# A change to a kernel

A Trainium2 kernel in raw Bass. Each change is traced through the code before it is run; then its result is given, and at the end why.

## The inputs

From the reference program:

~~~python
D_MODEL = 2048
BATCH = 1
SEQ = 256
DEPTH = 1
DEC_BATCH = 8
DEC_SEQ = 4
PAST_LEN = 256
PAGE_SIZE = 128
A_WIDTH = D_MODEL
A_GROUPS = 8
A_GROUP_DIM = A_WIDTH // A_GROUPS
CHUNK = 128
N_HEADS = 16
KV_HEADS = 4
HEAD_DIM = 128
Q_PER_KV = N_HEADS // KV_HEADS
ROPE_DIM = HEAD_DIM // 4
ROPE_THETA = 500000.0
CMP_BLOCK = 32
SLC_BLOCK = 64
CMP_PER_SLC = SLC_BLOCK // CMP_BLOCK
N_SELECT = 8
WINDOW = 512
Q_BLOCK = 128
SCALE = HEAD_DIM ** -0.5
N_GROUPS = 4
EXPERTS_PER_GROUP = 8
N_EXPERTS = N_GROUPS * EXPERTS_PER_GROUP
TOP_K_IN_GROUP = 2
EXPERT_DIM = 256
EPS = 1e-6
NEG = -1e30
FORCE_BONUS = 1e4
Q_COLS = N_HEADS * HEAD_DIM
KV_COLS = KV_HEADS * HEAD_DIM
IN_COLS = 2 * A_WIDTH + Q_COLS + 6 * KV_COLS + 3 * N_HEADS + 2 * D_MODEL
kernel_name = 'hybrid_gmlp_nsa_hmoe_step'
~~~

The reference program's inputs, by name, type and shape:

~~~text
x_prompt: float32 [1, 256, 2048]
x_sample: float32 [8, 4, 2048]
cache_k_cmp: float32 [1, 20, 128, 4, 128]
cache_v_cmp: float32 [1, 20, 128, 4, 128]
cache_k_slc: float32 [1, 20, 128, 4, 128]
cache_v_slc: float32 [1, 20, 128, 4, 128]
state_k_win: float32 [1, 8, 256, 4, 128]
state_v_win: float32 [1, 8, 256, 4, 128]
page_table: int32 [8, 2]
g_mix: float32 [1, 2048]
w_in: float32 [1, 2048, 13360]
a_ln_g: float32 [1, 2048]
a_ln_b: float32 [1, 2048]
a_w_s: float32 [1, 8, 128, 128]
a_b_s: float32 [1, 8, 128]
cmp_pe_k: float32 [1, 32, 128]
cmp_w1_k: float32 [1, 32, 128, 128]
cmp_w2_k: float32 [1, 128, 128]
cmp_pe_v: float32 [1, 32, 128]
cmp_w1_v: float32 [1, 32, 128, 128]
cmp_w2_v: float32 [1, 128, 128]
w_pa: float32 [1, 2048, 2048]
w_pb: float32 [1, 2048, 2048]
w_o: float32 [1, 2048, 2048]
g_ffn: float32 [1, 2048]
w_rg: float32 [1, 2048, 4]
b_rg: float32 [1, 4]
w_re: float32 [1, 2048, 32]
b_re: float32 [1, 32]
w_gate: float32 [1, 32, 2048, 256]
w_up: float32 [1, 32, 2048, 256]
w_down: float32 [1, 32, 256, 2048]
g_final: float32 [2048]
~~~

## The kernel

This version passes the check below. Parts that the changes do not touch are left out, as marked.

~~~python
from contextlib import ExitStack
import numpy as np
import concourse.bass as bass
from concourse import mybir
F32 = mybir.dt.float32
F32R = mybir.dt.float32r
I32 = mybir.dt.int32
U32 = mybir.dt.uint32
ALU = mybir.AluOpType
ACT = mybir.ActivationFunctionType
AX_X = mybir.AxisListType.X
ds = bass.ds
P = 128
D = 2048
KT = D // P
SEQ, DB, DT = 256, 8, 4
NS = DB * DT
TOK = SEQ + NS
ROWS = (P, P, NS)
NH, KVH, GQ, HD = 16, 4, 4, 128
RD, HALF = 32, 16
PAST = 256
PAGES = DB * PAST // P
CB = 32
NSEQ = DB + 1
NCB = PAST // CB
SCALE = float(HD) ** -0.5
EPS = 1e-6
NEG = -1e30
AG = 8
NG, EPG = 4, 8
NE = NG * EPG
ED = 256
CAP = 64
MAXCH = -(-TOK // CAP)
NOVF = 2 * TOK // CAP
NITEM = NE + NOVF
NOWHERE = 1 << 20
# ... lines 39 to 50 left out
def constants():
    f = np.float32
    c = np.zeros((P, CW), f)
    def put(name, a):
        o, w = CONSTS[name]
        a = np.asarray(a, f).reshape(a.shape[0], -1)
        c[:a.shape[0], o:o + w] = a
    r = np.arange(P)
    put("ident", np.eye(P))
    put("before", (r[:, None] < r[None, :]))
# ... lines 61 to 67 stand in the diff
    row_t = np.arange(NH * DT) % DT
    k = np.arange(NS)
    put("smask", np.where((k // DT)[None, None] == np.arange(DB)[None, :, None],
                          np.where((k % DT)[None, None] <= row_t[:, None, None], 0, NEG), NEG))
# ... lines 72 to 84 left out
    put("iota32", np.tile(np.arange(NE), (P, 1)))
    put("base32", np.tile(np.arange(NE) * CAP, (P, 1)))
    put("iota8", np.tile(np.arange(8), (P, 1)))
    put("ovf_no", np.tile(np.repeat(np.arange(NOVF), NE), (P, 1)))
# ... lines 89 to 92 left out
def bcast(ap, shape):
    return ap.broadcast_to(shape)
class Chain:
    def __init__(self, eng, sem):
        self.eng, self.sem, self.n, self.lead = eng, sem, 0, None
    def value(self):
        return self.n if self.lead is None else self.lead + self.n
    def link(self, ins):
        ins.then_inc(self.sem, 1)
        self.n += 1
        self.eng.wait_ge(self.sem, self.value())
def apart(eng, sem, value, passed):
    if not (isinstance(value, int) and value <= 0):
        eng.wait_ge(sem, value)
        eng.sem_inc(passed, 1)
def loop(eng, chain, count, body, last=False):
    start = chain.n if chain else 0
    body(0)
    if chain:
        per = chain.n - start
        chain.n = start
    with eng.Fori(1, count - last) as i:
        if chain and per:
            chain.lead = i * per
        body(i)
    if chain:
        assert chain.n == start + per
        chain.lead = None
        chain.n = start + per * (count - last)
    if last:
        body(count - 1)
def after(eng, sem, value):
    if not (isinstance(value, int) and value <= 0):
        eng.wait_ge(sem, value)
# ... lines 127 to 129 left out
def build(nc, a, outs, cap_debug=None):
    (y_prompt, y_sample, o_kcp, o_vcp, o_ksp, o_vsp, o_kwp, o_vwp,
     o_kcs, o_vcs, o_kss, o_vss, o_kws, o_vws, o_vchunk) = outs
    with ExitStack() as ctx:
        def sb(name, shape, dt=F32):
            return ctx.enter_context(nc.sbuf_tensor(name, shape, dt))
# ... lines 136 to 139 left out
        slot_d = nc.dram_tensor("slot_d", (NITEM * CAP, 2), I32, kind="Internal").ap()
# ... lines 141 to 151 left out
        qT = mem[:, Q0:Q0 + KT * TOK].rearrange("p (k t) -> p k t", k=KT)
        v_tok = mem[:, U0:U0 + 3 * D].rearrange("p (t c) -> p t c", t=3)
        uT = mem[:, U0 + 3 * D:K0].rearrange("p (k t) -> p k t", k=KT)
        kv = mem[:, K0:W0].rearrange("p (t c) -> p t c", t=3)
# ... lines 156 to 159 left out
        vx = mem[:, U0 + 4096:U0 + 8192].rearrange("p (b t c) -> p b t c", b=2, t=4)
# ... lines 161 to 189 left out
        kT = sb("kT", [P, 2, KVH, TOK])
        hidcT = sb("hidcT", [P, 2, NSEQ * KVH * NCB])
        kcT = sb("kcT", [P, NSEQ * KVH * NCB])
# ... lines 193 to 196 left out
        gbr = sb("gbr", [P, 3, NH, 3])
        gsm = sb("gsm", [NH * DT, DB, 3])
        att = xt[:].rearrange("p t d -> p (t d)")
        page_rows = att[:, 0:1024].rearrange("p (b c) -> p b c", b=2)
        rtmp = att[:, 1024:1024 + 48 * HALF].rearrange("p (k c) -> p k c", k=4)
# ... lines 202 to 210 stand in the diff
        hidc_st = att[:, 5472:5472 + KVH * NCB]
# ... lines 212 to 218 stand in the diff
        hid = kT[:].rearrange("p b h t -> p (b h t)")[0:CAP, KT * CAP + ED:KT * CAP + 2 * ED]
        hidT = sb("hidT", [P, 2, 2 * CAP + P - CAP], F32R)
        sig = kT[:].rearrange("p b h t -> p (b h t)")[:, 0:4 * TOK].rearrange("p (a c t) -> p a c t", a=2, c=2)
        wbr = att[:, 4096:4096 + KT * 48].rearrange("p (k c) -> p k c", k=KT)
        wr = sb("wr", [P, KT, NG + NE])
        rb = sb("rb", [P, NG + NE])
        lg = sb("lg", [P, 3, NG + NE])
        g8 = sb("g8", [P, 3, 8])
        mx8 = sb("mx8", [P, 3, 8])
# ... lines 228 to 242 stand in the diff
        ovf_cmp = kT[:].rearrange("p b h t -> p (b h t)")[:, 0:NOVF * NE].rearrange("p (o e) -> p o e", o=NOVF)
# ... lines 244 to 250 stand in the diff
            o, w = CONSTS[name]
# ... lines 252 to 257 stand in the diff
                  "stores_a stores_g stores_s "
                  "w_in0 w_in1 w_in2 w_in3 w_used "
                  "act_chain dve_chain pe_passed dve_passed pool_passed sp_passed "
                  "squares rstd_sq normed tp_full tp_free "
# ... lines 262 to 268 stand in the diff
                  "ids_ready slots_rdy xg_in xt_done xgh_done xgT_ready hg_done hid_done ht_done hidTh_done hidT_ready "
                  "y_act y_dve y_out piece_in0 piece_in1 piece_in2 piece_in3 piece_in4 piece_in5 hi_done lo_done piece_used "
                  "idx_ready out_idx_ready g_ffn_in o_idx o_xg o_w o_xt o_xgh o_xgT o_hg o_hid o_ht o_hidTh o_hidT o_hi o_lo o_used o_ya o_free o_yout "
                  "x2_done fin_sq fin_ready init_done dve_init kxT_full").split():
# ... lines 273 to 291 left out
        def _(sp):
            def load_x():
                for t in range(2):
                    sp.dma_start(xt[:, t, :], a["x_prompt"][0, t * P:(t + 1) * P, :]).then_inc(s.x_in, 16)
                sp.dma_start(xt[0:NS, 2, :], a["x_sample"].rearrange("b t d -> (b t) d")).then_inc(s.x_in, 16)
            load_x()
            def load(it, u, src, col):
# ... lines 299 to 301 left out
                sp.dma_start(ring[:, u], src[:, 8 * h:8 * h + 8, ds(col, 256)]).then_inc(w_sems[u], 16)
            def stream(first, count, src, col0):
                def body(it):
                    for u in range(4):
                        load(it, u, src, (it - first) * 512 + (col0 + 256 * (u // 2)))
# ... lines 307 to 328 left out
            def load_piece(e, q, done):
                if q < 4:
                    st = staging[q].rearrange("p (k c) -> p k c", k=4)
# ... lines 332 to 341 left out
            def experts(j):
                for b in range(2):
                    e = j * 2 + b
                    for q in range(6):
                        last = isinstance(e, int) and e == NE - 1
# ... lines 347 to 369 left out
            for t in range(3):
                sp.wait_ge(s.fin_ready, t + 1)
                dst = y_prompt[0, t * P:(t + 1) * P, :] if t < 2 else y_sample.rearrange("b t d -> (b t) d")
                sp.dma_start(dst, fin[t][0:ROWS[t]]).then_inc(s.stores_s, 16)
            sp.wait_ge(s.stores_s, 48)
            sp.wait_ge(s.stores_a, 16 * N_STORES_A)
# ... lines 376 to 385 stand in the diff
            pool.wait_ge(s.normed, 3)
            for n, cache in enumerate(("cache_k_cmp", "cache_v_cmp")):
                rows = a[cache].rearrange("l n t h d -> t (l n) (h d)")
# ... lines 389 to 401 left out
            def sequences(i):
                for b in range(2):
                    apart(pool, s.kxT_full, i * 8 + 4 * (b - 1), s.pool_passed)
                    apart(pool, s.tpv_done, i * 2 + (b - 1), s.pool_passed)
                    for u in range(2):
                        page = pool.value_load(ptab[0:1, ds(i * 4 + (2 * b + u), 1)], min_val=0, max_val=a["cache_k_slc"].shape[1] - 1)
                        pool.dma_start(kx[:, b, u], ks[:, ds(page, 1)].rearrange("p a c -> p (a c)")).then_inc(kvx_sems[b], 16)
                        pool.dma_start(vx[:, b, u], vs[:, ds(page, 1)].rearrange("p a c -> p (a c)")).then_inc(kvx_sems[b], 16)
                    pool.dma_start(kx[:, b, 2:4], kw[:, ds(i * 2 + b, 1)].rearrange("p a u c -> p (a u) c")).then_inc(kvx_sems[b], 16)
                    pool.dma_start(vx[:, b, 2:4], vw[:, ds(i * 2 + b, 1)].rearrange("p a u c -> p (a u) c")).then_inc(kvx_sems[b], 16)
            loop(pool, None, DB // 2, sequences)
            pool.wait_ge(s.tpv_done, DB)
# ... lines 414 to 417 left out
            for b in range(DB):
                r = slice(DT * b, DT * b + DT)
                pool.dma_start(wss_raw[r, :, r], a["a_w_s"][0, :, 0:DT, 0:DT].rearrange("g i j -> i g j")).then_inc(s.ws_in, 16)
            for t in range(2):
                pool.dma_start(sbias[:, :, t * P:(t + 1) * P], a["a_b_s"][0].partition_broadcast(P)).then_inc(s.ln_in, 16)
            for b in range(DB):
                pool.dma_start(sbias[:, :, SEQ + DT * b:SEQ + DT * b + DT], a["a_b_s"][0, :, 0:DT].partition_broadcast(P)).then_inc(s.ln_in, 16)
            pool.dma_start(ln_g, a["a_ln_g"][0].partition_broadcast(P)).then_inc(s.ln_in, 16)
            pool.dma_start(ln_b, a["a_ln_b"][0].partition_broadcast(P)).then_inc(s.ln_in, 16)
            pool.wait_ge(s.ws_in, 16 * (1 + DB))
            nc.gpsimd.affine_select(out=ws_raw, in_=ws_raw, compare_op=ALU.is_ge, fill=0.0, base=0,
                                    pattern=[[0, AG], [-1, P]], channel_multiplier=1).then_inc(s.ws_masked, 1)
            nc.gpsimd.affine_select(out=wss_raw, in_=wss_raw, compare_op=ALU.is_ge, fill=0.0, base=0,
                                    pattern=[[0, AG], [-1, NS]], channel_multiplier=1).then_inc(s.ws_masked, 1)
# ... lines 432 to 486 left out
        def _(act):
            ch = Chain(act, s.act_chain)
            A = nc.scalar.activation
# ... lines 490 to 500 left out
            def sum_squares(which, t, wait_sem, value):
# ... lines 502 to 504 left out
                A(squares_at[which][0:ROWS[t]], xt[0:ROWS[t], t, :], ACT.Square, accum_out=ss[0:ROWS[t], t:t + 1]).then_inc(s.squares, 1)
# ... lines 506 to 510 left out
            A(rstd[:], ss[:], ACT.Sqrt, bias=epsb[:, 0:1], scale=1.0 / D).then_inc(s.rstd_sq, 1)
            act.wait_ge(s.normed, 3)
            act.dma_start(wbr, w_view[:, :, C_BR:C_BR + 48]).then_inc(s.wbr_in, 16)
            def kv_even(i):
                act.wait_ge(s.w_used, chunk_done(i, 0))
                nc.scalar.copy(kv[:, 0:2, ds(i * 512, 256)], ps[:, 0:2, 0:256])
                nc.scalar.copy(kv[0:NS, 2, ds(i * 512, 256)], ps[0:NS, 2, 0:256]).then_inc(s.kv_ev_act, 1)
# ... lines 518 to 520 left out
            for t in range(3):
                r = ROWS[t]
                for c, src in enumerate((1, 2, 0)):
                    A(gbr[0:r, t, :, c], ps[0:r, 6, t * 48:(t + 1) * 48].rearrange("p (h c) -> p h c", c=3)[:, :, src], ACT.Sigmoid).then_inc(s.br_done, 1)
            act.wait_ge(s.roped, 1)
            for br, (op, os) in enumerate(((o_kcp, o_kcs), (o_vcp, o_vcs), (o_ksp, o_kss), (o_vsp, o_vss), (o_kwp, None), (o_vwp, None))):
                act.dma_start(op[0, 0].rearrange("(t p) h d -> p t (h d)", p=P), kv[:, 0:2, br * KVC:(br + 1) * KVC]).then_inc(s.stores_a, 16)
                if os is not None:
                    act.dma_start(os[0].rearrange("b t h d -> (b t) (h d)"), kv[0:NS, 2, br * KVC:(br + 1) * KVC]).then_inc(s.stores_a, 16)
                else:
                    dst = (o_kws, o_vws)[br - 4]
                    for b in range(DB):
                        act.dma_start(dst[0, b, PAST - DT:PAST].rearrange("t h d -> t (h d)"),
                                      kv[b * DT:(b + 1) * DT, 2, br * KVC:(br + 1) * KVC]).then_inc(s.stores_a, 16)
            act.wait_ge(s.gates_done, 1)
            act.dma_start(gate_d, gbr[0:NS, 2].rearrange("p h c -> p (h c)")).then_inc(s.gate_out, 16)
            act.wait_ge(s.gate_out, 16)
            for h in range(NH):
                act.dma_start(gsm[h * DT:(h + 1) * DT], gate_d.rearrange("(b t) (h c) -> t b h c", t=DT, c=3)[:, :, h, :]).then_inc(s.gate_in, 16)
            for n in range(2):
# ... lines 541 to 543 left out
                src = ps[:, n, 0:288].rearrange("p (s g h k) -> p s g h k", s=NSEQ, g=2, h=KVH)
                dst = hidcT[:, n].rearrange("p (s h g k) -> p s g h k", s=NSEQ, g=2, h=KVH)
                A(dst[:, :, 0], src[:, :, 0], ACT.Gelu_apprx_tanh)
                A(dst[:, :, 1], src[:, :, 1], ACT.Gelu_apprx_tanh).then_inc(s.cmp_hid, 1)
            def q_even(i):
# ... lines 549 to 574 stand in the diff
                    for h in (0, 2):
                        act.wait_ge(s.kxT_full, n * 4 + (h + 1))
# ... lines 577 to 587 stand in the diff
                    act.wait_ge(s.w_used, chunk_done(i + IT_V, b))
                    A(v_tok[:, 0:2, ds(i * 512 + b * 256, 256)], ps[:, 3 * b:3 * b + 2, 0:256], ACT.Gelu_apprx_tanh)
                    A(v_tok[0:NS, 2, ds(i * 512 + b * 256, 256)], ps[0:NS, 3 * b + 2, 0:256], ACT.Gelu_apprx_tanh).then_inc(s.v_ev, 1)
            loop(act, None, V_IT, v_act)
            act.wait_ge(s.rstd_sq, 2)
            A(rstd[:], mv[:, :, 1], ACT.Sqrt, bias=epsb[:, 0:1]).then_inc(s.rstd_sq, 1)
            act.wait_ge(s.v_ready, 1)
            act.dma_start(o_vchunk[0].rearrange("b t c -> (b t) c"), v_tok[0:NS, 2, :]).then_inc(s.stores_a, 16)
            def u_act(i):
                for b in range(2):
                    act.wait_ge(s.w_used, chunk_done(i + IT_U, b))
                    A(uT[:, ds(i * 4 + 2 * b, 2), :], ps[:, 3 * b:3 * b + 2, 0:TOK], ACT.Gelu_apprx_tanh).then_inc(s.u_ev, 1)
            loop(act, None, U_IT, u_act)
            def m_act(c):
                for half in range(2):
# ... lines 603 to 605 left out
                    A(sig[:, half], ps[:, 0:2, 0:TOK], ACT.Sigmoid).then_inc(s.m_ev_act, 1)
# ... lines 607 to 610 left out
            A(rstd[:], ss[:], ACT.Sqrt, bias=epsb[:, 0:1], scale=1.0 / D).then_inc(s.rstd_sq, 1)
# ... lines 612 to 615 left out
            for t in range(3):
                A(g8[:, t, 0:NG], lg[:, t, 0:NG], ACT.Exp, bias=rs[:, 0, t:t + 1], accum_out=rs[:, 1, t:t + 1]).then_inc(s.lg_done, 1)
            act.wait_ge(s.zsq, 2)
            A(rs[:, 3], rs[:, 2], ACT.Exp).then_inc(s.lg_done, 1)
            def round_weights(slot, q, arrived, n, done):
                act.wait_ge(arrived, n)
                nc.scalar.copy(split[slot][:, 0], staging[q]).then_inc(done, 1)
# ... lines 623 to 630 left out
            def rows_hi(b, full, n, done):
                act.wait_ge(full, n)
                nc.scalar.copy(xgT[b][:, 0, 0:KT * CAP].rearrange("p (n c) -> p n c", n=2), ps[:, 0:2, 0:8 * CAP]).then_inc(done, 1)
            def hidT_hi(bank, full, n, done):
                act.wait_ge(full, n)
                nc.scalar.copy(hidT[:, 0, 0:2 * CAP], ps[:, bank, 0:2 * CAP]).then_inc(done, 1)
# ... lines 637 to 651 left out
            def item(j):
                for b in range(2):
                    e = j * 2 + b
                    first = isinstance(e, int) and e == 0
# ... lines 656 to 691 left out
        def _(dve):
            ch = Chain(dve, s.dve_chain)
# ... lines 694 to 703 left out
            def evac(out, in_, gain=None):
                dve.wait_ge(s.tp_full, tp[0] + 1)
                bank = 6 + tp[0] % 2
                src = in_(ps[:, bank])
# ... lines 708 to 759 left out
            dve.sem_inc(s.roped, 1)
            dve.wait_ge(s.br_done, 9)
            link(V.tensor_tensor(gbr[:, :, :, 2], gbr[:, :, :, 2], bcast(c_("anyvalid").unsqueeze(2), [P, 3, NH]), ALU.mult))
            dve.sem_inc(s.gates_done, 1)
# ... lines 764 to 768 left out
            dve.sem_inc(s.kT_ready, 1)
            for n in range(2):
# ... lines 771 to 773 left out
                def pages(i, n=n, pe_b=pe_b):
                    for b in range(2):
                        dve.wait_ge(s.page_T, n * PAGES + (i * 2 + (b + 1)))
                        V.tensor_tensor(rowsT[:, ds(i * 1024 + b * 512, 512)].rearrange("p (a j) -> p a j", j=CB),
                                        ps[:, 6 + b].rearrange("p (a j) -> p a j", j=CB), pe_b, ALU.add).then_inc(s.page_ev, 1)
                loop(dve, ch, PAGES // 2, pages)
                for t in range(2):
                    dve.wait_ge(s.tp_full, tp[0] + 1)
                    V.tensor_tensor(rowsT[:, (16 + t) * 512:(17 + t) * 512].rearrange("p (a j) -> p a j", j=CB),
                                    ps[:, 6 + tp[0] % 2].rearrange("p (a j) -> p a j", j=CB), pe_b, ALU.add).then_inc(s.tp_free, 1)
                    tp[0] += 1
                if n == 0:
                    dve.wait_ge(s.kc_full, 1)
                    V.tensor_copy(kcT[:], ps[:, 2, 0:288]).then_inc(s.kc_ready, 1)
                else:
                    dve.wait_ge(s.vc_full, 1)
                    V.tensor_copy(vc_st, ps[0:NCB, 3]).then_inc(s.vc_ready, 1)
            def q_odd(i):
                dve.wait_ge(s.w_used, chunk_done(i + IT_Q, 1))
                V.tensor_copy(qT[:, ds(i * 4 + 2, 2), :], ps[:, 3:5, 0:TOK]).then_inc(s.q_ev_dve, 1)
# ... lines 794 to 798 left out
            def rope_q(i):
                dve.wait_ge(s.rot_full, i + 1)
                q4 = qT[0:RD, ds(i * 4, 4), :]
                part = scr2[0:RD].rearrange("p (h t) -> p h t", h=4)
                V.tensor_tensor(q4, q4, cosb, ALU.mult)
                link(V.tensor_tensor(part, ps[0:RD, 0:4, 0:TOK], sinb, ALU.mult))
                dve.sem_inc(s.rot_done, 1)
                link(V.tensor_tensor(q4, q4, part, ALU.add))
            loop(dve, ch, 4, rope_q)
# ... lines 808 to 875 stand in the diff
            def sample(i):
                for b in range(2):
                    n = i * 2 + b
                    st = stt[0:64, 0]
# ... lines 880 to 882 left out
                    link(V.tensor_copy(hidc_st, hidcT[:, 1, ds(n * (KVH * NCB), KVH * NCB)]))
                    dve.sem_inc(s.qp_ready, 1)
                    for h in (1, 3):
# ... lines 886 to 910 stand in the diff
            for half in range(2):
                evac(wsT[:, 4 * half:4 * half + 4, :], lambda p: p.rearrange("p (g i) -> p g i", g=4))
            evac(wssT, lambda p: p[0:NS, 0:256].rearrange("p (g i) -> p g i", g=AG))
# ... lines 914 to 921 left out
            dve.sem_inc(s.rstd_sq, 1)
            dve.wait_ge(s.rstd_sq, 3)
            link(V.reciprocal(rstd[:], rstd[:]))
            dve.wait_ge(s.ln_in, 16 * (4 + DB))
# ... lines 926 to 931 left out
            dve.sem_inc(s.v_ready, 1)
            dve.wait_ge(s.u_ev, 2 * U_IT)
            for k in range(KT):
# ... lines 935 to 937 left out
                V.tensor_tensor(uT[:, k, :], uT[:, k, :], t_, ALU.mult).then_inc(s.sp_done, 1)
            def merge(c):
                for half in range(2):
# ... lines 941 to 944 left out
                    if half == 0:
                        link(V.tensor_tensor(m2, ps[:, 3:5, 0:TOK], sig[:, 0], ALU.mult))
                        dve.sem_inc(s.m_ev_dve, 1)
                    else:
                        link(V.tensor_tensor(sig[:, 1], ps[:, 3:5, 0:TOK], sig[:, 1], ALU.mult))
                        link(V.tensor_tensor(m2, m2, sig[:, 1], ALU.add))
                        dve.sem_inc(s.m_ev_dve, 1)
# ... lines 952 to 1112 left out
        def _(pe):
            M = nc.tensor.matmul
            T = nc.tensor.transpose
# ... lines 1116 to 1185 left out
            for n in range(2):
# ... lines 1187 to 1207 left out
                if n == 0:
                    M(ps[:, 2, 0:288], w2[:, 0], hidcT[:, 0], start=True, stop=True).then_inc(s.kc_full, 1)
# ... lines 1210 to 1216 left out
            def q_(i):
# ... lines 1218 to 1223 left out
            def rot(i):
                after(pe, s.rot_done, i)
                for h in range(4):
                    ins = M(ps[0:RD, h, 0:TOK], c_("swap"), qT[:, ds(i * 4 + h, 1), :].rearrange("p a t -> p (a t)"), start=True, stop=True)
# ... lines 1228 to 1271 stand in the diff
                    pe.wait_ge(kvx_sems[b], i * 96 + 96)
                    for h in range(KVH):
                        if h < 2:
                            after(pe, (s.kx_ev_a, s.kx_ev_d)[h], n * 2)
# ... lines 1276 to 1289 left out
                            ins = M(ps[0:64, w, 256:288], qpad[:, h * 64:(h + 1) * 64], kT[:, w, h, SEQ:TOK], start=(h == 0), stop=(h == KVH - 1))
                    for h in range(KVH):
                        ins = M(ps[0:64, 0, 288:296], qpad[:, h * 64:(h + 1) * 64], kcT[:, ds(n * (KVH * NCB) + h * NCB, NCB)], start=(h == 0), stop=(h == KVH - 1))
                    ins.then_inc(s.t_full, 1)
# ... lines 1294 to 1302 stand in the diff
                    for h in range(KVH):
                        out = ps[:, 4, h * 16:(h + 1) * 16]
# ... lines 1305 to 1314 stand in the diff
            def v_(i):
                for b in range(2):
                    if not (isinstance(i, int)):
                        pe.wait_ge(s.v_ev, i * 2 + (b - 1))
# ... lines 1319 to 1334 left out
            for k in range(KT):
# ... lines 1336 to 1339 left out
                M(ps[:, k % 2, SEQ:TOK], v_tok[0:NS, 2, k * P:(k + 1) * P], wssT[:, g, :], start=True, stop=True).then_inc(s.sp_full, 1)
# ... lines 1341 to 1411 left out
            def item(j):
                for b in range(2):
                    e = j * 2 + b
                    last = isinstance(e, int) and e == NE - 1
# ... lines 1416 to 1466 left out
~~~

## The check

Each version is built for the chip and then run in the instruction-level simulator with its race detector on. The run must end, and the outputs must be finite and agree with the reference within bounds. A version can fail by a data race, a semaphore race, a deadlock, NaN or inf, wrong values, a read of memory that it has not written, or a refusal by the build. The simulator fills memory that was never written with NaN and refuses most reads of bytes that still belong to an earlier tile.

## Change 1, to the kernel above

~~~diff
--- before.py
+++ after.py
@@ -61,7 +61,8 @@
     put("ones", np.ones((P, P)))
     put("pmask", np.concatenate([np.zeros((P, P)), np.where(r[None, :] <= r[:, None], 0, NEG)], 1))
     ends = (np.arange(NCB) + 1) * CB - 1
-    put("cmask", np.stack([np.where(ends[None] <= (r + q * P)[:, None], 0, NEG) for q in range(2)], 1))
+    put("cmask", np.stack([np.where((ends[None] <= (r + q * P)[:, None]) | ((r + q * P) < CB - 1)[:, None], 0, NEG)
+                           for q in range(2)], 1))
     av = np.ones((P, 3))
     av[:CB - 1, 0] = 0
     put("anyvalid", av)
@@ -202,9 +203,13 @@
         q_st = att[:, 0:1024].rearrange("p (g t) -> p g t", g=GQ)
         v_st = att[:, 1024:1536].rearrange("p (t r d) -> p t r d", t=2, r=2)
         vc_st = att[0:NCB, 1536:2048]
-        pr = att[:, 2048:2048 + 2 * 584].rearrange("p (b c) -> p b c", b=2)
-        pT = att[:, 3216:3216 + 1024].rearrange("p (b c) -> p b c", b=2)
-        pcT = att[:, 4240:4240 + 384].rearrange("p (b c) -> p b c", b=2)
+        PR = 6 * P + 2 * NCB
+        pr = att[:, 2048:2048 + 2 * PR].rearrange("p (b c) -> p b c", b=2)
+        pT = att[:, 3616:3616 + 6 * P]
+        pcT = att[0:NCB, 4384:4384 + 2 * P]
+        tpr = att[0:NH * DT, 2048:2048 + 584]
+        tpT = att[:, 3616:3616 + 256]
+        tpcT = att[0:NS, 4384:4384 + 192]
         qpad = att[:, 4640:4640 + 320]
         vcs_st = att[0:NCB, 4960:5472]
         vch_st = att[0:NCB, 5504:5504 + HD]
@@ -212,7 +217,7 @@
         scr2 = att[:, D:D + 1152]
         squares_at = [mem[:, K0:K0 + D], mem[:, W0 + 3 * D:W0 + 4 * D], mem[:, 10 * D:11 * D]]
         hn_at = [[mem[:, o + D * t:o + D * (t + 1)] for t in range(3)] for o in (U0, W0)]
-        stt = sb("stt", [P, 2, 12])
+        stt = sb("stt", [P, 2, 24])
         bn = sb("bn", [P, 3, 4, 6])
         mv = sb("mv", [P, 3, 2])
         hgate = kT[:].rearrange("p b h t -> p (b h t)")[0:CAP, KT * CAP:KT * CAP + ED]
@@ -228,15 +233,15 @@
         mi8 = sb("mi8", [P, 3, 8], U32)
         mif = sb("mif", [P, 3, 8])
         goh = sb("goh", [P, 3, 8])
-        le4 = sb("le4", [P, 3, EPG, NG])
+        le4 = kT[:].rearrange("p b h t -> p (b h t)")[:, 1152:1248].rearrange("p (t i g) -> p t i g", t=3, i=EPG)
         le = sb("le", [P, 3, 8])
         rs = sb("rs", [P, 12, 3])
-        oh = sb("oh", [P, 3, 2, NE])
+        oh = kT[:].rearrange("p b h t -> p (b h t)")[:, 1248:1440].rearrange("p (t k e) -> p t k e", t=3, k=2)
         selm = sb("selm", [P, 3, NE])
         cnt = sb("cnt", [P, NE])
-        novf = sb("novf", [P, 3, NE])
+        novf = kT[:].rearrange("p b h t -> p (b h t)")[:, 1536:1632].rearrange("p (t e) -> p t e", t=3)
         posn = sb("posn", [P, 3, NE])
-        posn2 = sb("posn2", [P, 3, NE])
+        posn2 = kT[:].rearrange("p b h t -> p (b h t)")[:, 1440:1536].rearrange("p (t e) -> p t e", t=3)
         slotf = sb("slotf", [P, 3, 2])
         sloti = sb("sloti", [P, 3, 2], I32)
         ids = sb("ids", [P, 3, 2, 2], I32)
@@ -244,7 +249,6 @@
         ovf_ef = sb("ovf_ef", [P, NOVF + 1])
         ovf_e = sb("ovf_e", [P, NOVF + 1], I32)
         slots = sb("slots", [CAP, NITEM, 2], I32)
-        slot_fill = sb("slot_fill", [CAP, NITEM * 2], I32)
         idx_in = sb("idx_in", [CAP, 1], I32)
         idx_out = sb("idx_out", [CAP, 1], I32)
         def c_(name, rows=P):
@@ -252,6 +256,15 @@
             return cst[0:rows, o:o + w]
         ident = c_("ident")
         ps = ctx.enter_context(nc.psum_tensor("ps", [P, 8, 512], F32))
+        def score_parts(b):
+            for c, (w, at, wide) in enumerate(((0, 0, P), (1, 0, P), (0, 1, 2 * P), (1, 1, 2 * P), (0, 0, NCB), (1, 0, NCB))):
+                src = (2 * P if c >= 4 else 0) + w * wide
+                dst = (0, 2 * P, 6 * P)[c // 2] + w * wide
+                yield ps[:, 2 * b + at, src:src + wide], pr[:, b, dst:dst + wide], c
+        def kv_heads(eng, chain, heads):
+            def body(kh):
+                heads(kh, isinstance(kh, int) and kh == KVH - 1)
+            loop(eng, chain, KVH, body, last=True)
         S = {}
         for n in ("x_in consts_in small_in_in w_aux_in w1k_in w1v_in wbr_in br_in rows_out ln_in ws_in wss_in ptab_in "
                   "page_in0 page_in1 kv0_in kv1_in gate_out gate_in h2_out slot_fill_out slot_out slots_in yp_in "
@@ -262,7 +275,7 @@
                   "kv_ev_act kv_ev_dve br_full br_done gates_done roped kT_ready "
                   "page_T page_ev cmp_hid_full cmp_hid kc_full kc_ready vc_full vc_ready "
                   "q_ev_act q_ev_dve rot_full rot_done q_ready "
-                  "st_ready s_full s_free sc_ready p_exp p_ready pt_full pt_act pt_dve pv_done o_ev "
+                  "q_staged v_staged s_full sc_ready p_exp p_ready pt_full pt_act pt_dve pv_done o_ev "
                   "kx_ev_a kx_ev_d qp_ready t_full t_free tsc_ready tp_exp tp_ready tpt_full tpt_act tpt_dve tpv_done to_ev "
                   "pool_init v_ev v_ready u_ev sp_full sp_done "
                   "ws_masked m_ev_act m_ev_dve wo_ev zsq lg_full lg_done rank_full rank_done "
@@ -376,10 +389,10 @@
             sp.wait_ge(s.stores_g, 32)
         @block.gpsimd
         def _(pool):
-            nc.gpsimd.memset(slot_fill[:], NOWHERE).then_inc(s.init_done, 1)
+            nc.gpsimd.memset(slots[:], NOWHERE).then_inc(s.init_done, 1)
             pool.dma_start(ptab[:], a["page_table"].rearrange("b n -> (b n)").rearrange("(o n) -> o n", o=1)).then_inc(s.ptab_in, 16)
             pool.wait_ge(s.init_done, 1)
-            pool.dma_start(slot_d.rearrange("(c i) k -> c (i k)", c=CAP), slot_fill[:]).then_inc(s.slot_fill_out, 16)
+            pool.dma_start(slot_d.rearrange("(c i) k -> c i k", c=CAP), slots[:]).then_inc(s.slot_fill_out, 16)
             for src, dst in ((a["state_k_win"], o_kws), (a["state_v_win"], o_vws)):
                 pool.dma_start(dst[0, :, 0:PAST - DT], src[0, :, DT:PAST]).then_inc(s.stores_g, 16)
             pool.wait_ge(s.ptab_in, 16)
@@ -549,26 +562,23 @@
                 act.wait_ge(s.w_used, chunk_done(i + IT_Q, 0))
                 nc.scalar.copy(qT[:, ds(i * 4, 2), :], ps[:, 0:2, 0:TOK]).then_inc(s.q_ev_act, 1)
             loop(act, None, Q_IT, q_even)
-            def heads(kh):
+            def exps(n, b):
+                act.wait_ge(s.sc_ready, n + 1)
+                after(act, s.pt_full, n - 1)
+                for in_, out, c in score_parts(b):
+                    ins = A(out, in_, ACT.Exp, scale=SCALE, bias=stt[:, b, 6 + c:7 + c], accum_out=stt[:, b, 12 + c:13 + c])
+                ins.then_inc(s.p_exp, 1)
+            def heads(kh, last):
                 for g in range(GQ):
-                    for qt in range(2):
-                        n = kh * 8 + (g * 2 + qt)
-                        nk = P * (qt + 1)
-                        b = qt
-                        act.wait_ge(s.sc_ready, n + 1)
-                        st = stt[:, b]
-                        for c, part in enumerate((pr[:, b, 0:nk], pr[:, b, 256:256 + nk], pr[:, b, 512:520])):
-                            ins = A(part, part, ACT.Exp, bias=st[:, 3 + c:4 + c], accum_out=st[:, 6 + c:7 + c])
-                        ins.then_inc(s.p_exp, 1)
-                        act.wait_ge(s.pt_full, n + 1)
-                        after(act, s.pv_done, n - 1)
-                        if qt == 0:
-                            for w in range(2):
-                                ins = nc.scalar.copy(pT[:, b, w * 256:w * 256 + P], ps[:, 4, w * 256:w * 256 + P])
-                        else:
-                            ins = nc.scalar.copy(pT[:, b], ps[:, 4])
-                        ins.then_inc(s.pt_act, 1)
-            loop(act, None, KVH, heads)
+                    n = kh * GQ + g
+                    if not (last and g == GQ - 1):
+                        exps(n + 1, (g + 1) % 2)
+                    act.wait_ge(s.pt_full, n + 1)
+                    after(act, s.pv_done, n)
+                    nc.scalar.copy(pT[:, 0:4 * P], ps[:, 4])
+                    nc.scalar.copy(pT[:, 4 * P:6 * P], ps[:, 5, 0:2 * P]).then_inc(s.pt_act, 1)
+            exps(0, 0)
+            kv_heads(act, None, heads)
             def sample(i):
                 for b in range(2):
                     n = i * 2 + b
@@ -577,11 +587,11 @@
                         nc.scalar.copy(kxT[:, h], ps[:, 6]).then_inc(s.kx_ev_a, 1)
                     act.wait_ge(s.tsc_ready, n + 1)
                     st = stt[0:64, 0]
-                    for c, part in enumerate((pr[0:64, 0, 0:288], pr[0:64, 0, 288:576], pr[0:64, 0, 576:584])):
+                    for c, part in enumerate((tpr[:, 0:288], tpr[:, 288:576], tpr[:, 576:584])):
                         ins = A(part, part, ACT.Exp, bias=st[:, 3 + c:4 + c], accum_out=st[:, 6 + c:7 + c])
                     ins.then_inc(s.tp_exp, 1)
                     act.wait_ge(s.tpt_full, n + 1)
-                    nc.scalar.copy(pT[:, 0, 0:256], ps[:, 2, 0:256]).then_inc(s.tpt_act, 1)
+                    nc.scalar.copy(tpT[:, 0:256], ps[:, 2, 0:256]).then_inc(s.tpt_act, 1)
             loop(act, None, DB // 2, sample)
             def v_act(i):
                 for b in range(2):
@@ -808,68 +818,57 @@
             dve.sem_inc(s.q_ready, 1)
             dve.wait_ge(s.vc_ready, 1)
             dve.wait_ge(s.kc_ready, 1)
-            def heads(kh):
-                apart(dve, s.pv_done, kh * 8, s.dve_passed)
-                V.tensor_copy(q_st, qT[:, ds(kh * 4, 4), 0:SEQ])
+            def maxima(n, b):
+                dve.wait_ge(s.s_full, n + 1)
+                st = stt[:, b]
+                lo, hi = ps[:, 2 * b], ps[:, 2 * b + 1]
+                V.tensor_reduce(st[:, 2:4], hi.rearrange("p (w k) -> p w k", w=2), AX_X, ALU.max)
+                V.tensor_reduce(st[:, 0:2], lo[:, 0:2 * P].rearrange("p (w k) -> p w k", w=2), AX_X, ALU.max)
+                link(V.tensor_reduce(st[:, 4:6], lo[:, 2 * P:2 * P + 2 * NCB].rearrange("p (q k) -> p q k", q=2), AX_X, ALU.max))
+                V.tensor_scalar(st[:, 6:12], st[:, 0:6], -SCALE, None, ALU.mult).then_inc(s.sc_ready, 1)
+            def weigh(n, b):
+                dve.wait_ge(s.p_exp, n + 1)
+                st = stt[:, b]
+                link(V.reciprocal(st[:, 18:24], st[:, 12:18]))
+                gate = gbr[:, 0:2, ds(n, 1), :].rearrange("p q a c -> p q (a c)")
+                V.tensor_tensor(st[:, 0:4].rearrange("p (q w) -> p q w", q=2), st[:, 18:22].rearrange("p (q w) -> p q w", q=2), gate[:, :, 0:2], ALU.mult)
+                link(V.tensor_tensor(st[:, 4:6].unsqueeze(2), st[:, 22:24].unsqueeze(2), gate[:, :, 2:3], ALU.mult))
+                for c, m, k in ((0, 2, P), (2, 2, 2 * P), (4, 2, NCB)):
+                    part = pr[:, b, (0, 2 * P, 6 * P)[c // 2]:][:, 0:m * k].rearrange("p (w k) -> p w k", w=m)
+                    ins = V.tensor_tensor(part, part, bcast(st[:, c:c + 2].unsqueeze(2), [P, m, k]), ALU.mult)
+                ins.then_inc(s.p_ready, 1)
+            def leave(n, b):
+                apart(dve, s.pv_done, n + 1, s.dve_passed)
+                V.tensor_copy(qT[:, ds(n, 1), 0:SEQ].rearrange("p a t -> p (a t)"), ps[:, 6 + b, 0:SEQ]).then_inc(s.o_ev, 1)
+            def stage_q(kh):
+                V.tensor_copy(q_st, qT[:, ds(kh * GQ, GQ), 0:SEQ]).then_inc(s.q_staged, 1)
+            def stage_v(kh):
                 V.tensor_copy(vch_st, vc_st[:, ds(kh * HD, HD)])
                 for c, br in enumerate((3, 5)):
                     ins = V.tensor_copy(v_st[:, :, c], kv[:, 0:2, ds(kh * HD + br * KVC, HD)])
-                link(ins)
-                dve.sem_inc(s.st_ready, 1)
-                def scores(u):
-                    g, qt = u // 2, u % 2
-                    n = kh * 8 + u
-                    nk = P * (qt + 1)
-                    b = qt
-                    st = stt[:, b]
-                    dve.wait_ge(s.s_full, n + 1)
-                    after(dve, s.pt_full, n - 1)
-                    S2 = ps[:, 2 * b:2 * b + 2]
-                    sc = pr[:, b, 0:512].rearrange("p (w k) -> p w k", w=2)
-                    V.scalar_tensor_tensor(out=sc[:, :, 0:nk], in0=S2[:, :, 0:nk], scalar=SCALE,
-                                           in1=bcast(c_("pmask")[:, 2 * P - nk:2 * P].unsqueeze(1), [P, 2, nk]),
-                                           op0=ALU.mult, op1=ALU.add)
-                    link(V.scalar_tensor_tensor(out=pr[:, b, 512:520], in0=S2[:, 0, 256:264], scalar=SCALE,
-                                                in1=c_("cmask")[:, qt * NCB:(qt + 1) * NCB], op0=ALU.mult, op1=ALU.add))
-                    dve.sem_inc(s.s_free, 1)
-                    V.tensor_reduce(st[:, 0:2], sc[:, :, 0:nk], AX_X, ALU.max)
-                    link(V.tensor_reduce(st[:, 2:3], pr[:, b, 512:520], AX_X, ALU.max))
-                    V.tensor_scalar(st[:, 3:6], st[:, 0:3], -1.0, None, ALU.mult).then_inc(s.sc_ready, 1)
-                def weigh(u):
-                    g, qt = u // 2, u % 2
-                    n = kh * 8 + u
-                    nk = P * (qt + 1)
-                    b = qt
-                    st = stt[:, b]
-                    dve.wait_ge(s.p_exp, n + 1)
-                    link(V.reciprocal(st[:, 9:12], st[:, 6:9]))
-                    link(V.tensor_tensor(st[:, 6:9], st[:, 9:12], gbr[:, qt, ds(kh * 4 + g, 1), :].rearrange("p a c -> p (a c)"), ALU.mult))
-                    V.tensor_scalar(pr[:, b, 0:nk], pr[:, b, 0:nk], st[:, 6:7], None, ALU.mult)
-                    V.tensor_scalar(pr[:, b, 256:256 + nk], pr[:, b, 256:256 + nk], st[:, 7:8], None, ALU.mult)
-                    V.tensor_scalar(pr[:, b, 512:520], pr[:, b, 512:520], st[:, 8:9], None, ALU.mult).then_inc(s.p_ready, 1)
-                def leave(u):
-                    g, qt = u // 2, u % 2
-                    n = kh * 8 + u
-                    b = qt
-                    apart(dve, s.pv_done, n + 1, s.dve_passed)
-                    V.tensor_copy(qT[:, ds(kh * 4 + g, 1), qt * P:(qt + 1) * P].rearrange("p a t -> p (a t)"), ps[:, 6 + b, 0:P]).then_inc(s.o_ev, 1)
-                def cmp_out(u):
-                    n = kh * 8 + u
-                    b = u % 2
+                ins.then_inc(s.v_staged, 1)
+            def heads(kh, last):
+                for g in range(GQ):
+                    n = kh * GQ + g
+                    b = g % 2
+                    weigh(n, b)
+                    if not (last and g == GQ - 1):
+                        maxima(n + 1, 1 - b)
+                    if g == GQ - 2 and not last:
+                        stage_q(kh + 1)
+                    if not (isinstance(n, int) and n == 0):
+                        leave(n - 1, 1 - b)
+                        if g == 0:
+                            stage_v(kh)
                     dve.wait_ge(s.pt_full, n + 1)
-                    after(dve, s.pv_done, n - 1)
-                    V.tensor_copy(pcT[0:NCB, b, 0:P], ps[0:NCB, 5, 0:P]).then_inc(s.pt_dve, 1)
-                scores(0)
-                for u in range(8):
-                    if u < 7:
-                        scores(u + 1)
-                    weigh(u)
-                    if u:
-                        leave(u - 1)
-                    cmp_out(u)
-                leave(7)
-            loop(dve, ch, KVH, heads)
-            dve.wait_ge(s.o_ev, 8 * KVH)
+                    after(dve, s.pv_done, n)
+                    V.tensor_copy(pcT, ps[0:NCB, 5, 2 * P:4 * P]).then_inc(s.pt_dve, 1)
+            stage_q(0)
+            maxima(0, 0)
+            stage_v(0)
+            kv_heads(dve, ch, heads)
+            leave(NH - 1, 1)
+            dve.wait_ge(s.o_ev, NH)
             dve.wait_ge(s.gate_in, 16 * NH)
             link(V.memset(qpad, 0.0))
             qpv = qpad.rearrange("p (h r) -> p h r", h=KVH)[:, :, 0:16].rearrange("p h (g t) -> p h g t", g=GQ)
@@ -886,25 +885,25 @@
                         dve.wait_ge(s.kxT_full, n * 4 + (h + 1))
                         V.tensor_copy(kxT[:, h], ps[:, 7]).then_inc(s.kx_ev_d, 1)
                     dve.wait_ge(s.t_full, n + 1)
-                    sc = pr[0:64, 0, 0:576].rearrange("p (w k) -> p w k", w=2)
+                    sc = tpr[:, 0:576].rearrange("p (w k) -> p w k", w=2)
                     V.tensor_scalar(sc[:, :, 0:256], ps[0:64, 0:2, 0:256], SCALE, None, ALU.mult)
                     V.scalar_tensor_tensor(out=sc[:, :, 256:288], in0=ps[0:64, 0:2, 256:288], scalar=SCALE,
                                            in1=bcast(c_("smask", 64)[:, ds(n * NS, NS)].unsqueeze(1), [64, 2, NS]),
                                            op0=ALU.mult, op1=ALU.add)
-                    link(V.tensor_scalar(pr[0:64, 0, 576:584], ps[0:64, 0, 288:296], SCALE, None, ALU.mult))
+                    link(V.tensor_scalar(tpr[:, 576:584], ps[0:64, 0, 288:296], SCALE, None, ALU.mult))
                     V.tensor_reduce(st[:, 0:2], sc, AX_X, ALU.max)
-                    link(V.tensor_reduce(st[:, 2:3], pr[0:64, 0, 576:584], AX_X, ALU.max))
+                    link(V.tensor_reduce(st[:, 2:3], tpr[:, 576:584], AX_X, ALU.max))
                     V.tensor_scalar(st[:, 3:6], st[:, 0:3], -1.0, None, ALU.mult).then_inc(s.tsc_ready, 1)
                     dve.wait_ge(s.tp_exp, n + 1)
                     link(V.reciprocal(st[:, 9:12], st[:, 6:9]))
                     link(V.tensor_tensor(st[:, 6:9], st[:, 9:12], gsm[:, ds(n, 1), :].rearrange("p a c -> p (a c)"), ALU.mult))
                     for c, (lo, hi) in enumerate(((0, 288), (288, 576), (576, 584))):
-                        ins = V.tensor_scalar(pr[0:64, 0, lo:hi], pr[0:64, 0, lo:hi], st[:, 6 + c:7 + c], None, ALU.mult)
+                        ins = V.tensor_scalar(tpr[:, lo:hi], tpr[:, lo:hi], st[:, 6 + c:7 + c], None, ALU.mult)
                     ins.then_inc(s.tp_ready, 1)
                     dve.wait_ge(s.tpt_full, n + 1)
                     V.tensor_copy(vcs_st, ps[0:NCB, 5])
-                    V.tensor_copy(pcT[0:NS, 0, 0:P], ps[0:NS, 3, 0:P])
-                    V.tensor_copy(pcT[0:NCB, 0, P:P + 64], ps[0:NCB, 3, P:P + 64]).then_inc(s.tpt_dve, 1)
+                    V.tensor_copy(tpcT[0:NS, 0:P], ps[0:NS, 3, 0:P])
+                    V.tensor_copy(tpcT[0:NCB, P:P + 64], ps[0:NCB, 3, P:P + 64]).then_inc(s.tpt_dve, 1)
                     apart(dve, s.tpv_done, n + 1, s.dve_passed)
                     V.tensor_copy(qT[:, :, ds(n * DT + SEQ, DT)], ps[:, 4, 0:64].rearrange("p (h t) -> p h t", t=DT)).then_inc(s.to_ev, 1)
             loop(dve, ch, DB // 2, sample)
@@ -1228,44 +1227,62 @@
                 ins.then_inc(s.rot_full, 1)
             loop(pe, None, 4, rot)
             pe.wait_ge(s.q_ready, 1)
-            def heads(kh):
-                pe.wait_ge(s.st_ready, kh + 1)
-                def scores(u):
-                    g, qt = u // 2, u % 2
-                    n = kh * 8 + u
-                    nk = P * (qt + 1)
-                    after(pe, s.s_free, n - 1)
+            def scores(n, kh, g):
+                b = g % 2
+                if g == 0:
+                    pe.wait_ge(s.q_staged, kh + 1)
+                after(pe, s.p_exp, n - 1)
+                for qt, (in_tile, tri) in enumerate(((P, 0), (2 * P, P))):
                     q_ = q_st[:, g, qt * P:(qt + 1) * P]
                     for w in range(2):
-                        M(ps[:, 2 * qt + w, 0:nk], q_, kT[:, w, ds(kh, 1), 0:nk].rearrange("p a t -> p (a t)"), start=True, stop=True)
-                    M(ps[:, 2 * qt, 256:264], q_, kcT[:, ds(kh * NCB + DB * KVH * NCB, NCB)], start=True, stop=True).then_inc(s.s_full, 1)
-                def values(u):
-                    g, qt = u // 2, u % 2
-                    n = kh * 8 + u
-                    b = qt
-                    pe.wait_ge(s.p_ready, n + 1)
-                    after(pe, s.pt_act, n)
-                    after(pe, s.pt_dve, n)
-                    for w in range(2):
-                        for k in range(qt + 1):
-                            T(ps[:, 4, w * 256 + k * P:w * 256 + (k + 1) * P], pr[:, b, w * 256 + k * P:w * 256 + (k + 1) * P], ident)
-                    T(ps[0:NCB, 5, 0:P], pr[:, b, 512:520], ident).then_inc(s.pt_full, 1)
-                    pe.wait_ge(s.pt_act, n + 1)
-                    pe.wait_ge(s.pt_dve, n + 1)
-                    after(pe, s.o_ev, n - 1)
-                    first = True
-                    for w in range(2):
-                        for k in range(qt + 1):
-                            M(ps[:, 6 + b, 0:P], v_st[:, k, w, :], pT[:, b, w * 256 + k * P:w * 256 + (k + 1) * P], start=first, stop=False)
-                            first = False
-                    M(ps[:, 6 + b, 0:P], vch_st, pcT[0:NCB, b, 0:P], start=False, stop=True).then_inc(s.pv_done, 1)
-                scores(0)
-                for u in range(8):
-                    if u < 7:
-                        scores(u + 1)
-                    values(u)
-            loop(pe, None, KVH, heads)
-            pe.wait_ge(s.o_ev, 8 * KVH)
+                        out = ps[:, 2 * b + qt, w * in_tile:(w + 1) * in_tile]
+                        M(out, q_, kT[:, w, ds(kh, 1), 0:in_tile].rearrange("p a t -> p (a t)"), start=True, stop=False)
+                        M(out[:, tri:tri + P], ident, c_("pmask")[:, P:2 * P], start=False, stop=True)
+                    out = ps[:, 2 * b, 2 * P + qt * NCB:2 * P + (qt + 1) * NCB]
+                    M(out, q_, kcT[:, ds(kh * NCB + DB * KVH * NCB, NCB)], start=True, stop=False)
+                    ins = M(out, ident, c_("cmask")[:, qt * NCB:(qt + 1) * NCB], start=False, stop=True)
+                ins.then_inc(s.s_full, 1)
+            def values(n, b):
+                pe.wait_ge(s.pt_act, n + 1)
+                pe.wait_ge(s.pt_dve, n + 1)
+                after(pe, s.o_ev, n - 1)
+                out = ps[:, 6 + b, 0:2 * P]
+                for w in range(2):
+                    M(out, v_st[:, 0, w, :], pT[:, w * 2 * P:(w + 1) * 2 * P], start=(w == 0), stop=False)
+                M(out, vch_st, pcT, start=False, stop=False)
+                for w in range(2):
+                    ins = M(out[:, P:2 * P], v_st[:, 1, w, :], pT[:, (4 + w) * P:(5 + w) * P], start=False, stop=(w == 1))
+                ins.then_inc(s.pv_done, 1)
+            def transposes(n, b):
+                pe.wait_ge(s.p_ready, n + 1)
+                after(pe, s.pt_act, n)
+                after(pe, s.pt_dve, n)
+                for w in range(2):
+                    T(ps[:, 4, 2 * w * P:(2 * w + 1) * P], pr[:, b, w * P:(w + 1) * P], ident)
+                    for k in range(2):
+                        c = (2 + 2 * w + k) * P
+                        out = ps[:, 4, (2 * w + 1) * P:(2 * w + 2) * P] if k == 0 else ps[:, 5, w * P:(w + 1) * P]
+                        T(out, pr[:, b, c:c + P], ident)
+                for qt in range(2):
+                    ins = T(ps[0:NCB, 5, (2 + qt) * P:(3 + qt) * P], pr[:, b, 6 * P + qt * NCB:6 * P + (qt + 1) * NCB], ident)
+                ins.then_inc(s.pt_full, 1)
+            def heads(kh, last):
+                for g in range(GQ):
+                    n = kh * GQ + g
+                    b = g % 2
+                    if g < GQ - 1:
+                        scores(n + 1, kh, g + 1)
+                    elif not last:
+                        scores(n + 1, kh + 1, 0)
+                    if not (isinstance(n, int) and n == 0):
+                        if g == 1:
+                            pe.wait_ge(s.v_staged, kh + 1)
+                        values(n - 1, 1 - b)
+                    transposes(n, b)
+            scores(0, 0, 0)
+            kv_heads(pe, None, heads)
+            values(NH - 1, 1)
+            pe.wait_ge(s.o_ev, NH)
             def sample(i):
                 for b in range(2):
                     n = i * 2 + b
@@ -1294,9 +1311,9 @@
                     apart(pe, s.tp_ready, n + 1, s.pe_passed)
                     for w in range(2):
                         for k in range(2):
-                            T(ps[:, 2, (2 * w + k) * 64:(2 * w + k + 1) * 64], pr[0:64, 0, w * 288 + k * P:w * 288 + (k + 1) * P], ident[0:64, 0:64])
-                        T(ps[0:NS, 3, w * 64:(w + 1) * 64], pr[0:64, 0, w * 288 + 256:w * 288 + 288], ident[0:64, 0:64])
-                    T(ps[0:NCB, 3, 128:192], pr[0:64, 0, 576:584], ident[0:64, 0:64]).then_inc(s.tpt_full, 1)
+                            T(ps[:, 2, (2 * w + k) * 64:(2 * w + k + 1) * 64], tpr[:, w * 288 + k * P:w * 288 + (k + 1) * P], ident[0:64, 0:64])
+                        T(ps[0:NS, 3, w * 64:(w + 1) * 64], tpr[:, w * 288 + 256:w * 288 + 288], ident[0:64, 0:64])
+                    T(ps[0:NCB, 3, 128:192], tpr[:, 576:584], ident[0:64, 0:64]).then_inc(s.tpt_full, 1)
                     pe.wait_ge(s.tpt_act, n + 1)
                     pe.wait_ge(s.tpt_dve, n + 1)
                     after(pe, s.to_ev, n)
@@ -1305,10 +1322,10 @@
                         for w in range(2):
                             for k in range(2):
                                 c = (2 * w + k) * 64 + h * 16
-                                M(out, vx[:, b, 2 * w + k, h * HD:(h + 1) * HD], pT[:, 0, c:c + 16], start=(w == 0 and k == 0), stop=False)
+                                M(out, vx[:, b, 2 * w + k, h * HD:(h + 1) * HD], tpT[:, c:c + 16], start=(w == 0 and k == 0), stop=False)
                             c = (3 + 2 * w) * KVC + h * HD
-                            M(out, kv[0:NS, 2, c:c + HD], pcT[0:NS, 0, w * 64 + h * 16:w * 64 + h * 16 + 16], start=False, stop=False)
-                        ins = M(out, vcs_st[:, h * HD:(h + 1) * HD], pcT[0:NCB, 0, 128 + h * 16:128 + h * 16 + 16], start=False, stop=True)
+                            M(out, kv[0:NS, 2, c:c + HD], tpcT[0:NS, w * 64 + h * 16:w * 64 + h * 16 + 16], start=False, stop=False)
+                        ins = M(out, vcs_st[:, h * HD:(h + 1) * HD], tpcT[0:NCB, 128 + h * 16:128 + h * 16 + 16], start=False, stop=True)
                     ins.then_inc(s.tpv_done, 1)
             loop(pe, None, DB // 2, sample)
             pe.wait_ge(s.to_ev, DB)
~~~

### Trace

1. Hunks in order.
 - `cmask`: rows below CB-1 become 0.
 - `att` views: `PR` = 784, new `pr`, `pT`, `pcT`, `tpr`, `tpT`, `tpcT`.
 - `stt` grows from 12 to 24 columns.
 - `le4`, `oh`, `novf`, `posn2` move into `kT`; `slot_fill` becomes `slots`.
 - Helpers `score_parts` and `kv_heads` are added.
 - Semaphores `st_ready` and `s_free` go; `q_staged` and `v_staged` come.
 - Prompt attention is rewritten on ACT, DVE and PE: 16 units n instead of 32, score banks 2b and 2b+1, transposes in 4 and 5, outputs in 6+b.
 - The sample loop changes view names only.

2. Space. `pr` covers 2048 to 3616 (2 x 784), `pT` 3616 to 4384, `pcT` 4384 to 4640, and `qpad` starts at 4640. `tpr` ends at 2632, `tpT` at 3872, `tpcT` at 4576. Nothing prompt-side overlaps, and sbuf shrinks overall.

3. Masks. Is NEG safe when added before scaling? Each row of `pmask[:, P:2P]` has its diagonal open, so the maximum is a real score and masked entries exponentiate to 0. A fully masked `cmask` row would subtract two numbers near 1e29 with rounding. The new condition zeroes such rows, and `av[:CB - 1, 0] = 0` with the `anyvalid` multiply gates them out.

4. Written-bits in `scores`. Bank 2b+1, w=0: 0:256 with start=True, then the mask on 128:256 with start=False; w=1 then starts on 256:512. Each start clears the bank's bits, but the previous group has already received its mask, and only bits, not data, are cleared. Bank 2b takes 0:128, 128:256, 256:264 and 264:272, each pair adjacent. In `values`, 256 columns are started once and the later pieces add where bits are set; no other start touches bank 6+b. `stop` on a sub-range has no effect on the chip.

5. Layout. `score_parts` puts parts at 0, 128, 256, 512, 768 and 776, total 784. `maxima` fills `st` 0:2 (qt0), 2:4 (qt1) and 4:6 (cmp), matching c. The gate view [P, 2, 3] has order slc, win, cmp, because the sigmoid loop uses sources (1, 2, 0). Transposes give bank 4 per w: qt0 tile 0, then qt1 tile 0. Bank 5 holds qt1 tile 1 for w=0 and w=1, then cmp at 256:512. `pT[:, w*256:(w+1)*256]` is therefore 256 queries for key tile 0, and `pT[:, (4+w)*P:]` is tile 1 for the second half. The matmul shapes agree.

6. Score banks and `pr`. `scores(n+1)` waits `p_exp` >= n, so exps(n-1), the last user of those banks, is done. n=0: scores(1) waits for nothing, and banks 2 and 3 were released by `q_ready`. exps(n+1) rewrites `pr[1-b]` after `pt_full` >= n, that is after transposes(n-1). `stt` 6:12 for n+2 is written after weigh(n+1), hence after exps(n) ended.

7. Staging. Is `q_st` overwritten too early? `stage_q(kh + 1)` follows `maxima(n + 1)` at g=2, which waits for the g=3 scores: closed. `leave` writes only query heads already staged. `stage_v(kh)` follows `leave(n - 1)` at g=0, which waits `pv_done` >= n, so the previous head's last `values` is over. PE waits `v_staged` >= kh+1 at g=1, before the first values of that head. Counts are 1 outside plus one per kh >= 1.

8. Liveness, trip n=0: scores(0) -> maxima(0) -> exps(0) -> weigh(0), with scores(1) already issued; then maxima(1), and transposes(0) on `p_ready` 1. Middle n=3: scores(4) needs `q_staged` 2, given on DVE in trip 2 after scores(3); no cycle. n=15: no scores, no maxima and no exps(16); PE does values(14) and transposes(15), then `values(NH - 1, 1)`, and DVE ends with `leave(15)`. `o_ev` reaches 16.

9. Chain counts. body(0) links 2 in each weigh and 1 in each maxima: 12. body(i) also gives 12, since the skipped `leave` has no link. `chain.n` is set to start + 36, then the last body runs with integers. The assertion holds.

10. Engine completion. DVE is strict FIFO, so an increment on the last of several copies covers the earlier ones; each read-after-write through `st` has a `link` before it (reciprocal, second gate product, third reduce). Operands are one PSUM input or SBUF pairs on equal start partitions, so they are legal.

11. PSUM bank 5. After `pt_full` >= n+1, ACT runs `nc.scalar.copy(pT[:, 4 * P:6 * P], ps[:, 5, 0:2 * P])` and DVE runs `V.tensor_copy(pcT, ps[0:NCB, 5, 2 * P:4 * P])`. Does anything order them? Neither waits for the other; both share bank 5 and partitions 0 to 7, at disjoint columns. The old code kept ACT on bank 4 and DVE on bank 5. The Trainium skill's PSUM page counts even read against read in one bank and quadrant as a collision on silicon. Yet both are reads of disjoint bytes, so no value depends on their order; a detector built on conflicting reads and writes sees nothing. The printed lines do not say which kind runs. This stays open. PE rewrites bank 5 only after `pt_act` and `pt_dve` >= n, so no write is involved.

12. `kT` aliases. `le4` 1152:1248, `oh` 1248:1440, `posn2` to 1536 and `novf` to 1632 lie inside 2304 columns, beyond `sig` (1152) and `ovf_cmp` (288). They meet `hgate` and `hid` at 1024:1536, which are expert results. Those need gathered rows and so the slots computed from the routing; the routing lines themselves are left out.

13. `slots` is memset, then copied to `slot_d` after `init_done`. Its later reload depends on the scatter, which must follow that fill; those waits are in lines left out. The byte order c, i, k is unchanged.

14. Sample loop. `tpr` is first written after `o_ev` >= 16, when all prompt transposes and values are done. `tpcT` reuses `pcT` after the same wait. `tpT` is written after `tpt_full`.

15. Weighing. Orders, counts and layouts close. The riskiest new access is the unordered pair of reads in bank 5, a real hazard on silicon; what keeps bytes safe there is `after(pe, s.pt_act, n)` with `after(pe, s.pt_dve, n)`. The forecast is a pass, with a reported bank conflict as the main alternative.

Verdict before the run: it passes the check (chance of passing: 62 in 100).

### Result

The version failed with a data race.

~~~text
PsumBankConflict: PSUM bank conflict (core 0): Activation READ(ps) and the earlier DVE READ(ps) both use PSUM bank 5, partitions 0-31, and nothing orders them: the earlier instruction is DVE instruction #137 and engine Activation is only synchronized with DVE instructions through #136.
Prior Instruction I-2464 : DVE TensorCopy wait:S[pt_full]>=1 out=[dt.float32@xt_set+4384:[[6144, 8], [1, 256]]] in=[dt.float32@ps_set+2816:[[4096, 8], [1, 256]]]  update:S[pt_dve]++1
Current Instruction I-1484 : ACT TensorCopy out=[dt.float32@xt_set+4128:[[6144, 128], [1, 256]]] in=[dt.float32@ps_set+2560:[[4096, 128], [1, 256]]]  update:S[pt_act]++1
~~~

## Trying a fix

Step 11 found it: the message's ACT copy at ps offset 2560 and DVE copy at 2816 are the two unordered bank 5 reads. Making ACT wait for `pt_dve` before its second copy orders them, while the bank 4 copy stays free.

~~~diff
--- before.py
+++ after.py
@@ -577,4 +577,5 @@
                     after(act, s.pv_done, n)
                     nc.scalar.copy(pT[:, 0:4 * P], ps[:, 4])
+                    act.wait_ge(s.pt_dve, n + 1)
                     nc.scalar.copy(pT[:, 4 * P:6 * P], ps[:, 5, 0:2 * P]).then_inc(s.pt_act, 1)
             exps(0, 0)
~~~

DVE's bank 5 read for unit n now ends before ACT's begins, and its read for n+1 follows `pt_full`, which PE raises only after `pt_act`. No cycle arises: DVE's copy needs `pt_full` and values(n-1), and `maxima(n + 1)` needs only scores already issued. The next `pt_dve` increment is ordered after this wait through PE. The remaining risk is a fault hidden behind this one, such as the `kT` aliases or left-out waits on `slots`. Chance of passing: 77 in 100.

The patched version passed the check.

The run confirms that ordering the two bank 5 reads is enough for the whole check, and the `kT` and `slots` risks named in the forecast brought no failure; it was not run on a chip. The patch cures the fault. It gives up the overlap of ACT's bank 5 copy with DVE's `pcT` copy, while ACT's bank 4 copy needs no such wait. DVE could instead wait for `pt_act` before its copy.

## Why change 1 failed

The deciding rule, from the Trainium skill's PSUM page, is that two engines must be ordered by bank and quadrant, reads against reads included, whatever the columns. Before the change ACT evacuated only bank 4 of the transposes and DVE only bank 5. A run on a chip can be harmed: that page measured ScalarE and VectorE reads colliding, with an error and mostly wrong data.

The trace in hindsight. Step 11 cited the collision rule, then left the point open and leaned to a pass: "a detector built on conflicting reads and writes sees nothing" allows for a detector narrower than the rule just stated. That "no value depends on their order" misses the danger: two reads with no order between them can run at the same time, and by the PSUM page the values read can then be wrong, whichever read comes first. The common bank and the lack of any wait between the two copies were enough to forecast a data race.

Step 15 says "Orders, counts and layouts close", which is false of the orders, since its next sentence names the unordered pair. It also says the bytes are kept safe by `after(pe, s.pt_act, n)` with `after(pe, s.pt_dve, n)`. Those hold back PE's next transposes and do nothing between the two readers; the patched version adds the wait that does.

A small slip in step 12: `novf` lies at 1536:1632, past `hid`, so it does not meet the 1024:1536 range.

To carry over. When a change repacks PSUM results, list for each bank and 32-partition quadrant every engine that touches it, and require an order between two engines even when both only read disjoint columns.
